# A change to a kernel

A Trainium2 kernel in raw Bass. Each change is traced through the code before it is run; then its result is given, and at the end why.

## The inputs

From the reference program:

~~~python
D_MODEL = 1024
BATCH = 1
SEQ = 512
DEPTH = 2
HEAD_DIM = 64
ATTN_W = D_MODEL // 2
N_Q_HEADS = ATTN_W // HEAD_DIM
N_KV_HEADS = N_Q_HEADS // 4
GQA_GROUP = N_Q_HEADS // N_KV_HEADS
KV_W = N_KV_HEADS * HEAD_DIM
CONV_W = D_MODEL // 4
CONV_HEADS = CONV_W // HEAD_DIM
CONV_K = 3
FFT_W = D_MODEL // 4
FFT_GROUP_DIM = 64
FFT_GROUPS = FFT_W // FFT_GROUP_DIM
MIX_W = ATTN_W + CONV_W + FFT_W
IN_SIZES = (ATTN_W, KV_W, KV_W, ATTN_W, CONV_W, CONV_W, CONV_W, CONV_W, FFT_W, FFT_W)
IN_W = sum(IN_SIZES)
GRID_W = 64
ROPE_THETA = 10000.0
ROPE_HALF = HEAD_DIM // 2
Q_BLOCK = 128
RMS_EPS = 1e-6
LN_EPS = 1e-5
DEEPNORM_ALPHA = (2 * DEPTH) ** 0.25
DEEPNORM_BETA = (8 * DEPTH) ** -0.25
ADA_SCALE = 0.1
N_EVEN = (DEPTH + 1) // 2
N_ODD = DEPTH // 2
D_FF = 2816
FFN_RES = 0.5
NORM_EPS = 1e-6
CHUNK = 64
CONV_W_2 = 4
GLA_HEADS = 4
GLA_DK = 64
GLA_DV = 128
GLA_LORA = 16
GLA_GATE_NORM = 16.0
GLA_QK = GLA_HEADS * GLA_DK
GLA_V = GLA_HEADS * GLA_DV
GDN_HEADS = 4
GDN_DK = 128
def setup_inputs(seed=0):
    out = dict(first_inputs(seed))
    for name, value in second_inputs(seed + 1).items():
        if name != "x":
            out[name + "_2"] = value
    return out
def setup_inputs(seed=0):
    import zlib
    import numpy as np
    out = dict(_drawn_inputs(seed))
    spreads = {}
    factors = {'b_ada': 4.133,
     'q_gain': 8.0,
     'k_gain': 8.0,
     'rwkv_a0_2': 3.509,
     'rwkv_k_k_2': 12.143,
     'rwkv_ln_w_2': 2.96,
     'rwkv_ln_b_2': 6.693,
     'lru_ba_2': 64.0,
     'lru_bx_2': 45.066,
     'lru_conv_b_2': 3.206}
    for name, (base, spread) in spreads.items():
        noise = np.random.default_rng([zlib.crc32(name.encode()), seed]).standard_normal(out[name].shape)
        drawn = base * np.exp(spread * noise) if base else spread * noise
        out[name] = __import__('jax').numpy.asarray(drawn.astype(out[name].dtype))
    for name, factor in factors.items():
        out[name] = (out[name] * factor).astype(out[name].dtype)
    return out
~~~

## The kernel

This version passes the check below. Parts that the changes do not touch are left out, as marked.

~~~python
from contextlib import ExitStack
import numpy as np
import concourse.bass as bass
from concourse import mybir
F32 = mybir.dt.float32
F32R = mybir.dt.float32r
ALU = mybir.AluOpType
ACT = mybir.ActivationFunctionType
AX_X = mybir.AxisListType.X
P = 128
D = 1024
T = 512
# ... lines 13 to 16 left out
CH = 64
NCH = T // CH
# ... lines 19 to 23 left out
RING_BANKS = 6
# ... lines 25 to 34 left out
GLR_ROW, DA_ROW, DB_ROW, EG_ROW, ED_ROW = 0, 32, 64, 0, 96
LX0, LY0, R0, RK0, RV0, WA0, GL0, N_ODD = 0, 4, 0, 4, 8, 12, 13, 22
U_LX, U_LY, U_WA, U_K, U_R, U_V, U_GL = 0, 4, 8, 9, 13, 17, 21
# ... lines 38 to 87 left out
    def signal(step=None):
# ... lines 89 to 98 left out
def write_program(nc, known, x_in, w_k, w_d0, w_d1, w_ada, vec_in, cst_in, small_in, dft_in, out):
    with ExitStack() as ctx:
# ... lines 101 to 116 left out
        GATE = sb("silu_gate", [P, 4, T])
        RSTD = sb("rstd", [P, 2, T])
        MOD = sb("modulation", [P, 2, 24])
        STAT = sb("softmax_stats", [P, 4, 32])
        LRUV = sb("lru_vectors", [P, 16])
        STATE = sb("state", [P, 4 * P])
        PS = [ctx.enter_context(nc.psum_tensor(f"bank{i}", [P, T], F32)) for i in range(8)]
# ... lines 124 to 128 left out
        tile_copied = sem("tile_copied")
# ... lines 130 to 133 left out
        pe_signal, pe_so_far, pe_done = step_counter("pe", sem("pe_steps"), known, seen)
        act_signal, act_so_far, act_done = step_counter("act", sem("act_steps"), known, seen)
        dve_signal, dve_so_far, dve_done = step_counter("dve", sem("dve_steps"), known, seen)
        def v(name, j=0):
            return VEC[:, VCOL[name] + j:VCOL[name] + j + 1]
# ... lines 139 to 141 left out
        def tile(i):
            return BIG[:, i, :]
        def by_tt(ap):
            return ap.rearrange("p (t c) -> p t c", t=TT)
        def by_chunk(ap):
            return ap.rearrange("p (n c) -> p n c", c=CH)
        def mask4(name):
            return cst(name).unsqueeze(1).broadcast_to([P, TT, P])
        def mask_chunks(name):
            return cst(name + "c").unsqueeze(1).broadcast_to([P, 4, CH])
        def col(tt, w=P):
            return slice(tt * w, tt * w + w)
        def loaded(u):
            return w_loaded[u % SLOTS], 16 * (u // SLOTS + 1)
        COUNT = {name: count for name, count, _ in STREAM}
        COPIED, n_copied = {}, 0
        for name, count, _ in STREAM:
# ... lines 159 to 161 left out
        def dense_bank(name, j):
            if name.startswith("firstout"):
                return PS[(1, 2, 3, 4, 5, 0)[j % 6]]
            if name == "mixout1":
                return PS[1 + j % 6]
# ... lines 167 to 173 stand in the diff
        def cumulated(j):
            return tile((12, 23)[j % 2])
        def probs(p, s):
            return GATE[:, s, :] if p % 2 else tile(22 + s)
        FFN_GROUPS = []
        for q, half in enumerate(HALVES):
# ... lines 180 to 183 left out
        def ffn_bank(*group):
            return PS[ffn_group(*group) % RING_BANKS]
# ... lines 186 to 195 left out
        INV = {"gdn": ([tile(i) for i in (17, 18, 19, 20)], [tile(i) for i in (41, 42, 43, 24)],
                       [tile(i) for i in (4, 5, 6, 7)], [tile(21), tile(12)], [tile(22), tile(23)])}
        KEYED = [tile(i) for i in (32, 33, 34, 35)]
# ... lines 199 to 205 stand in the diff
        def mask_heads(name):
            return cst(name + "c").unsqueeze(1).broadcast_to([P, 8, CH])
        def token_head(base, tt, r, j, s):
            return tile(base + j)[r:r + CH, tt * P + CH * s:tt * P + CH * s + CH]
# ... lines 210 to 213 left out
        def _(sp):
# ... lines 215 to 220 left out
            def load(u, kind, at):
                if u >= SLOTS:
                    sp.wait_ge(unit_split, u - SLOTS + 1)
                sp.dma_start(RING[:, u % SLOTS:u % SLOTS + 1, 0:WIDTH[kind]],
                             views[kind][:, at:at + 1, :]).then_inc(w_loaded[u % SLOTS], 16)
# ... lines 226 to 240 left out
        def _(pool):
            for l in range(DEPTH):
                pool.wait_ge(tile_copied, COPIED[f"first{l}"] + N_FIRST)
                pool.dma_start(BIG[:, 32:40, :], dft_in).then_inc(dft_in_s, 16)
        @block.tensor
        def _(pe):
            def mm(o, lhsT, rhs, start=True, stop=True):
                return pe.matmul(o, lhsT, rhs, start=start, stop=stop, skip_group_check=True)
            def step(ins, *name):
                ins.then_inc(*pe_signal(name if len(name) > 1 else name[0]))
# ... lines 251 to 292 left out
            def project(name):
                u0, c0 = UNIT0[name], COPIED[name]
                for j in range(LEAD):
                    if c0 + j >= RING_BANKS:
                        pe.wait_ge(tile_copied, c0 + j - RING_BANKS + 1)
                leading_units(u0, [dense_bank(name, j)[:] for j in range(LEAD)], name)
                for j in range(LEAD, COUNT[name]):
                    pe.wait_ge(unit_split, u0 + j + 1)
                    if c0 + j >= RING_BANKS:
                        pe.wait_ge(tile_copied, c0 + j - RING_BANKS + 1)
# ... lines 303 to 317 left out
            def token_major(name, t0, n, bank):
                for t in range(n):
                    pe.wait_ge(tile_copied, COPIED[name] + t0 + t + 1)
# ... lines 321 to 323 left out
            def first_block(l):
                name = f"first{l}"
                u0, c0 = UNIT0[name], COPIED[name]
                def part(j, a, b):
                    o, wh, wl = dense_bank(name, j)[:], WH[:, (u0 + j) % SPLIT, :], WL[:, (u0 + j) % SPLIT, :]
                    if a == 0:
                        pe.wait_ge(unit_split, u0 + j + 1)
                        if j >= FILLING + 2:
                            pe.wait_ge(tile_copied, c0 + j - 1)
                        elif FILLING > j >= 4:
                            pe.wait_ge(tile_copied, c0 + j - 3)
# ... lines 335 to 358 left out
                def fill(p, i):
                    at = 4 * p + i
# ... lines 361 to 375 left out
                def turn(p, s):
# ... lines 377 to 379 left out
                    else:
                        pe.wait_ge(tile_copied, c0 + FILLING)
# ... lines 382 to 393 left out
                def fourier_mix():
                    pe.wait_ge(consts_in, 64)
                    pe.wait_ge(tile_copied, c0 + FU0 + 1)
# ... lines 397 to 399 left out
                def fourier_features(tt):
                    if tt == 0:
                        pe.wait_ge(*act_done("fmix", l))
                    elif tt == 1:
                        pe.wait_ge(tile_copied, c0 + N_FIRST)
# ... lines 405 to 448 left out
                u0, c0 = UNIT0[name], COPIED[name]
# ... lines 450 to 464 left out
                for j in range(LEAD, KT):
                    pe.wait_ge(unit_split, u0 + j + 1)
                    if j >= 6:
                        pe.wait_ge(tile_copied, c0 + j - 5)
# ... lines 469 to 534 left out
            def linear_attention():
                m = "gla"
                pe.wait_ge(tile_copied, COPIED["mix0"] + N_EVEN)
# ... lines 538 to 576 left out
            def delta_rule():
# ... lines 578 to 621 left out
                for c in range(NCH):
                    r, tt = CH * (c % 2), c // 2
                    if c:
                        pe.wait_ge(*dve_done("dstate", c - 1))
                        for h in range(4):
                            ins = mm(PS[0][:, col(h)], INV[m][1][h][:, col(tt)], STATE[:, col(h)])
                        step(ins, "dws", c)
                        for h in range(4):
                            mm(PS[4 + h][:, col(c, CH)], STATE[:, col(h)], tile(13 + h)[:, col(c, CH)],
                               start=(c == 1), stop=False)
                    pe.wait_ge(*dve_done("dv", c))
                    if c < NCH - 1:
# ... lines 634 to 643 left out
            def odd_projection():
                name = "mix1"
                u0, c0 = UNIT0[name], COPIED[name]
                def part(j, a, b):
# ... lines 648 to 654 stand in the diff
                    if b == KT:
                        ins.then_inc(unit_used, 1)
                def lru_gates(j):
                    pe.wait_ge(*dve_done("lconv", j))
                    if j:
                        pe.wait_ge(*act_done("lgate", j - 1))
                    else:
                        pe.wait_ge(*act_done("sd", ("pre", name)))
                    mm(PS[6][:], SMALL[:, SCOL["lwa"] + j * P:SCOL["lwa"] + (j + 1) * P], tile(8 + j))
# ... lines 664 to 675 stand in the diff
                    step(ins, "kk2")
                def key_roots(j):
                    pe.wait_ge(*dve_done("krstd"))
                    if j >= 2:
                        pe.wait_ge(*dve_done("kk", j - 2))
                    step(mm(PS[6 + j % 2][:], cst("pick")[:, col(j)], tile(22)), "kroot", j)
# ... lines 682 to 702 stand in the diff
                    elif j == 18:
                        key_roots(2)
                        key_roots(3)
            def rwkv():
                def matrices(tt):
                    if tt:
                        pe.wait_ge(*dve_done("rmasked", tt - 1))
                    for bank, left in ((0, 28), (2, 4)):
                        for j in range(4):
                            for c in (2 * tt, 2 * tt + 1):
                                r = CH * (c % 2)
                                for s in range(2):
                                    f = slice(CH * s, CH * s + CH)
                                    ins = mm(PS[bank + s][r:r + CH, col(j)].rearrange("p (x c) -> p x c", x=2),
# ... lines 717 to 725 stand in the diff
                def each_matrix():
                    for j in range(4):
                        for s in range(2):
                            for r in (0, CH):
                                yield j, s, r, hc(2 * j + s)
                def key_values(tt):
                    pe.wait_ge(*act_done("rtok", tt, 0))
                    pe.wait_ge(*dve_done("raak", tt))
                    for j, s, r, h in each_matrix():
                        ins = mm(PS[4][r:r + CH, h], GATE[r:r + CH, tt, h], token_head(8, tt, r, j, s))
# ... lines 736 to 759 left out
                def solve(tt):
# ... lines 761 to 766 left out
                    if tt < 2:
                        pe.wait_ge(*act_done("rtok", 3, g))
# ... lines 769 to 780 left out
                def from_state(c):
# ... lines 782 to 785 left out
                    pe.wait_ge(*dve_done("rstate", c - 1))
# ... lines 787 to 821 left out
                def group_norm(tt, stage):
# ... lines 823 to 827 left out
                    elif stage == 1:
# ... lines 829 to 832 left out
                    elif stage == 2:
# ... lines 834 to 845 left out
                def leading(k):
# ... lines 847 to 853 left out
                    for j in range(LEAD):
                        ins = mm(dense_bank("mixout1", j)[:], WH[:, (u0 + j) % SPLIT, col(k)], H[:, KT + k, :],
# ... lines 856 to 867 stand in the diff
                    key_values(tt - 1)
                    tokens(tt)
# ... lines 870 to 891 left out
                for n in range(12):
# ... lines 893 to 895 left out
                    elif n % 3 == 1:
# ... lines 897 to 906 left out
                u0, c0 = UNIT0[name], COPIED[name]
                for j in range(LEAD, KT):
                    pe.wait_ge(unit_split, u0 + j + 1)
                    if j >= 6:
                        pe.wait_ge(tile_copied, c0 + j - 5)
                    elif j == 5:
# ... lines 913 to 938 left out
        def _(act):
            def a(o, i, func, *name, bias=0.0, scale=1.0, chain=True, accum=None):
                extra = {} if accum is None else {"accum_out": accum}
                ins = nc.scalar.activation(o, i, func, bias=bias, scale=scale, **extra)
                ins.then_inc(*act_signal((name if len(name) > 1 else name[0]) if name else None))
                if chain:
                    act.wait_ge(*act_so_far())
# ... lines 946 to 965 left out
            def project(name, dest=None, scale=None):
                u0, c0 = UNIT0[name], COPIED[name]
                for j in range(COUNT[name]):
                    if dest is not None:
# ... lines 970 to 972 left out
                        nc.scalar.activation(tile(dest + j), dense_bank(name, j)[:], ACT.Copy,
                                             scale=1.0 if scale is None else scale(j)).then_inc(tile_copied, 1)
# ... lines 975 to 991 left out
            def first_block(l):
                name = f"first{l}"
                u0, c0 = UNIT0[name], COPIED[name]
                def evict(j, func):
# ... lines 996 to 998 left out
                    nc.scalar.activation(tile(j), dense_bank(name, j)[:], func).then_inc(tile_copied, 1)
# ... lines 1000 to 1018 left out
                for p in range(PAIRS + 1):
# ... lines 1020 to 1029 left out
                    for s in range(2):
                        if p < PAIRS:
# ... lines 1032 to 1035 left out
                            a(probs(p, s), PS[2 * (p % 2) + s][:], ACT.Exp, "exp", l, p, s, bias=STAT[:, 1, w:w + 1],
                              scale=0.125, accum=STAT[:, 2, w:w + 1], chain=False)
# ... lines 1038 to 1082 left out
            def invert(m):
                lt, _, _, _, ps = INV[m[0]]
# ... lines 1085 to 1090 left out
            def linear_attention():
                act.wait_ge(tile_copied, COPIED["mix0"] + N_EVEN)
# ... lines 1093 to 1109 left out
            def delta_rule():
# ... lines 1111 to 1138 left out
                for h in range(4):
                    act.wait_ge(*pe_done("dtok", h))
                    for tt in range(TT):
                        c = tt * P + h
                        cols = tile(23)
                        a(tile(37 + h)[:, col(tt)], PS[h][:, col(tt)], ACT.Copy, scale=STAT[:, 1, 4 * tt + h:4 * tt + h + 1],
                          chain=False)
                        a(tile(29 + h)[:, col(tt)], PS[h][:, col(tt)], ACT.Copy,
                          scale=cols[:, c + ED_ROW:c + ED_ROW + 1], chain=False)
                    for tt in range(TT):
                        c = tt * P + h
                        last = dict(chain=False)
                        name = ("dtok", h) if tt == TT - 1 else ()
                        a(tile(8 + h)[:, col(tt)], PS[4 + h][:, col(tt)], ACT.Copy, *name,
                          scale=tile(23)[:, c + DB_ROW:c + DB_ROW + 1], **last)
# ... lines 1154 to 1161 left out
            def lru_lambda():
                a(LRUV[:, 0:4], v4("lam"), ACT.Abs)
                a(LRUV[:, 0:4], LRUV[:, 0:4], ACT.Exp, "lam", scale=-1.0, chain=False)
            def odd_projection():
                name = "mix1"
                u0, c0 = UNIT0[name], COPIED[name]
                def key_decays(j):
                    act.wait_ge(*dve_done("rcum", j))
                    a(tile(18 + j), cumulated(j), ACT.Exp, scale=DECAY, chain=False)
                    a(cumulated(j), cumulated(j), ACT.Exp, "rexp", j, scale=-DECAY, chain=False)
                def key_gain(j):
                    if j:
                        act.wait_ge(*dve_done("kgated", j - 1))
                    act.wait_ge(*act_done("rgate", j))
                    a(cst("sel"), tile(28 + j), ACT.Identity, "kgain", j, scale=v("ka", j), bias=ONE_LESS_KA[:, j:j + 1],
                      chain=False)
                for j in range(N_ODD):
                    if j > LEAD:
                        high(u0 + j + SPLIT)
                    act.wait_ge(tile_copied, c0 + j + 1)
                    if j < U_LY:
                        a(tile(8 + j), tile(LX0 + j), ACT.Identity, "lconv", j, scale=v("lconv", 12 + j),
                          bias=v("lconvb", j), chain=False)
                    elif j < U_WA:
                        a(GATE[:, j - U_LY, :], tile(LY0 + j - U_LY), ACT.Square, "gelu0", j - U_LY,
                          scale=float(np.sqrt(0.044715)), chain=False)
                    else:
                        if U_K <= j < U_R:
                            act.wait_ge(*dve_done("gelu", j - U_K))
                        elif j == U_R:
                            act.wait_ge(*dve_done("lmult0", 3))
                        elif j == U_V:
# ... lines 1194 to 1205 stand in the diff
                        for i in range(4):
# ... lines 1207 to 1234 stand in the diff
                    elif j >= 18:
                        if j == 18:
                            key_decays(1)
                        elif j >= 20:
# ... lines 1239 to 1242 left out
                for i in range(4):
                    act.wait_ge(*dve_done("ylru", i))
                    a(tile(Y_MIX[1][i]), GATE[:, i, :], ACT.Copy, "ylru", i, chain=False)
                act.wait_ge(*dve_done("shift", U_GL))
                a(tile(GL0), tile(GL0), ACT.Sigmoid, "gsig", chain=False)
            def rwkv():
                for tt in range(TT):
# ... lines 1250 to 1256 stand in the diff
                a(Z[3], PS[4][:], ACT.Copy, "rz", 3, chain=False)
                def output(tt):
                    act.wait_ge(*pe_done("ryc", 2 * tt + 1))
# ... lines 1260 to 1280 left out
                def deviation(tt):
                    act.wait_ge(*pe_done("gvar", tt))
                    a(tile(12)[:, P:2 * P], PS[0][:, 0:P], ACT.Sqrt, "gsd", tt, bias=v("epsg"), chain=False)
# ... lines 1284 to 1291 left out
                for k in range(4):
# ... lines 1293 to 1295 left out
                    elif k == 2:
# ... lines 1297 to 1342 left out
        def _(dve):
            ve = nc.vector
            def d(ins, *name, chain=True, pair=False):
                ins.then_inc(*dve_signal((name if len(name) > 1 else name[0]) if name else None))
                steps, value = dve_so_far()
                if pair:
                    dve.wait_ge(steps, value - 1)
                elif chain:
                    dve.wait_ge(steps, value)
            def stt(o, a, s, b, op0, op1):
                return ve.scalar_tensor_tensor(out=o, in0=a, scalar=s, in1=b, op0=op0, op1=op1)
# ... lines 1354 to 1436 left out
            def first_block(l):
                name = f"first{l}"
                u0, c0 = UNIT0[name], COPIED[name]
# ... lines 1440 to 1450 left out
                for j in range(FILLING):
                    low(u0 + j + SPLIT)
                    if K0 <= j < V0:
                        dve.wait_ge(tile_copied, c0 + j + 1)
# ... lines 1455 to 1470 left out
                def conv(j, part):
                    u, y, w = GATE[:, 3, :], tile(CU[j]), 6 * l + j
                    if part == 0:
                        dve.wait_ge(tile_copied, c0 + CB[j] + 1)
# ... lines 1475 to 1511 left out
            def residual(l):
                for k in range(KT):
                    dve.wait_ge(tile_copied, COPIED[f"firstout{l}"] + k + 1)
                    d(stt(X[:, k, :], X[:, k, :], ALPHA, tile(24 + k), ALU.mult, ALU.add), "res", l, k, chain=False)
                    low(UNIT0[f"firstout{l}"] + k + SPLIT)
            def project_scaled(name):
                u0, c0 = UNIT0[name], COPIED[name]
                for j in range(COUNT[name]):
                    dve.wait_ge(unit_used, u0 + j + 1)
                    ve.tensor_tensor(tile(j), dense_bank(name, j)[:], RSTD[:, 1, :], ALU.mult).then_inc(tile_copied, 1)
# ... lines 1522 to 1562 left out
            def invert(m):
                lt, xs, xts, nts, _ = INV[m[0]]
# ... lines 1565 to 1590 left out
            def linear_attention():
                dve.wait_ge(tile_copied, COPIED["mix0"] + N_EVEN)
# ... lines 1593 to 1604 left out
                for j in range(2):
                    dve.wait_ge(*pe_done("kv", j))
                    for c in range(NCH - 1):
                        kv = PS[4 + 2 * j + c // 4][:, col(c % 4)]
                        last = ("states",) if j == 1 and c == NCH - 2 else ()
# ... lines 1610 to 1620 left out
            def delta_rule():
# ... lines 1622 to 1668 left out
                for c in range(NCH):
# ... lines 1670 to 1675 left out
                    if c < NCH - 1:
                        dve.wait_ge(*pe_done("dupd", c))
                        if c == 0:
                            d(ve.tensor_copy(STATE[:], PS[1][:]), "dstate", c)
                        else:
                            for h in range(4):
                                d(stt(STATE[:, col(h)], STATE[:, col(h)], tile(33 + h)[:, c * CH + CH - 1:c * CH + CH],
                                      PS[1][:, col(h)], ALU.mult, ALU.add), *(("dstate", c) if h == 3 else ()),
                                  chain=(h == 3))
                head_norms("gdn", 4, Y_MIX[0][4:], v("gdnn"), DZ0)
            def lru_lambda():
                dve.wait_ge(*act_done("lam"))
                z, s, s2, acc = (LRUV[:, 4 * i:4 * i + 4] for i in range(4))
                d(ve.tensor_scalar(s, z, 2.0, None, ALU.add))
# ... lines 1690 to 1692 left out
                d(ve.tensor_scalar(acc, s2, 1 / 17, 1 / 15, ALU.mult, ALU.add))
                for n in (13, 11, 9, 7, 5, 3, 1):
                    d(ve.tensor_tensor(acc, acc, s2, ALU.mult))
                    d(ve.tensor_scalar(acc, acc, 1 / n, None, ALU.add))
                d(ve.tensor_tensor(acc, acc, s, ALU.mult))
                d(ve.tensor_scalar(z, v4("lam"), -1.0, 0.0, ALU.mult, ALU.max))
                d(stt(z, acc, 2.0, z, ALU.mult, ALU.add))
                d(ve.tensor_scalar(LRUV[:, 8:12], z, -8.0, None, ALU.mult))
                d(ve.tensor_scalar(LRUV[:, 12:16], z, 8.0, None, ALU.mult), "lam")
            def odd_projection():
                name = "mix1"
                u0, c0 = UNIT0[name], COPIED[name]
                mu = VEC[:, VCOL["mu"]:VCOL["mu"] + 14]
                d(ve.tensor_scalar(KEPT[:, 0:14], mu, -1.0, 1.0, ALU.mult, ALU.add), chain=False)
                d(ve.tensor_scalar(ONE_LESS_KA[:, 0:4], v4("ka"), -1.0, 1.0, ALU.mult, ALU.add))
                def lru_conv(j):
                    dve.wait_ge(*act_done("lconv", j))
                    for lag in range(1, 4):
                        x, y = tile(LX0 + j), tile(8 + j)
                        d(stt(y[:, lag:T], x[:, 0:T - lag], v("lconv", 4 * (3 - lag) + j), y[:, lag:T],
                              ALU.mult, ALU.add), *(("lconv", j) if lag == 3 else ()))
                def gelu_inner(j):
                    dve.wait_ge(*act_done("gelu0", j))
                    g = GATE[:, j, :]
                    d(stt(g, g, 1.0, tile(LY0 + j), ALU.add, ALU.mult), "gelu0", j, chain=False)
# ... lines 1718 to 1729 stand in the diff
                    d(ve.tensor_tensor(m, m, tile(14 + j), ALU.mult))
                    d(ve.tensor_tensor(m, m, tile(8 + j), ALU.mult))
                    d(ve.tensor_tensor_scan(tile(14 + j), tile(18 + j), m, 0.0, ALU.mult, ALU.add), "lscan", j, chain=False)
                def lru_out(j):
# ... lines 1734 to 1740 stand in the diff
                    d(stt(tile(t)[:, 1:T], raw(j)[:, 0:T - 1], v("mu", t), tile(t)[:, 1:T], ALU.mult, ALU.add),
                      "shift", j, chain=False)
                def cumulate(j):
                    dve.wait_ge(*act_done("rgate", j))
                    dve.wait_ge(*pe_done("rlora", 3))
                    dve.wait_ge(*pe_done("kk2"))
                    if j >= 2:
                        dve.wait_ge(*dve_done("rkb", j - 2))
                    d(ve.tensor_tensor_scan(cumulated(j), cst("reset"), tile(18 + j), 0.0, ALU.mult, ALU.add), "rcum", j,
                      chain=False)
                def unit_keys(j):
                    dve.wait_ge(*pe_done("kroot", j))
                    d(stt(tile(24 + j), tile(RK0 + j), v("kk", j), PS[6 + j % 2][:], ALU.mult, ALU.mult), "kk", j, chain=False)
                def decayed(j):
                    k, r, kk, b = tile(RK0 + j), tile(R0 + j), tile(24 + j), tile(28 + j)
# ... lines 1756 to 1760 left out
                    d(stt(tile(14 + j), r, v("rk", j), k, ALU.mult, ALU.mult), "bonus0", j, chain=False)
                    dve.wait_ge(*act_done("rexp", j))
                    d(ve.tensor_copy(STAT[:, 2, 8 * j:8 * j + 8], by_chunk(e)[:, :, CH - 1]), chain=False)
                    kc, ec = by_chunk(kk), by_chunk(e)
                    d(stt(kc[:, :, 1:CH], kc[:, :, 1:CH], -1.0, ec[:, :, 0:CH - 1], ALU.mult, ALU.mult), chain=False)
# ... lines 1766 to 1768 left out
                    d(ve.tensor_tensor(k, k, inverse, ALU.mult), "rkb", j, chain=False)
                for j in range(N_ODD):
                    dve.wait_ge(unit_used, u0 + j + 1)
                    if j < U_WA:
                        o = tile(j)
                    else:
                        o = raw(j)
                        if j >= U_WA + 2:
                            dve.wait_ge(*dve_done("shift", j - 2))
# ... lines 1778 to 1801 stand in the diff
                    elif j == 18:
                        unit_keys(0)
                        unit_keys(1)
                        decayed(0)
                    elif j == 19:
                        cumulate(2)
                        unit_keys(2)
                        unit_keys(3)
                        decayed(1)
                    elif j >= 20:
# ... lines 1812 to 1830 stand in the diff
                    def masked(o, bank, x, name, *step):
                        x4 = PS[bank].rearrange("p (j x c) -> p j x c", j=4, x=2)[:, :, x, :]
                        d(ve.tensor_tensor(o, x4, mask_chunks(name), ALU.mult), *step, chain=False)
                    for s in range(2):
# ... lines 1835 to 1840 stand in the diff
                        masked(BIG[:, 4:8, at], 2 + s, 0, "incl", *(("rmasked", tt) if s else ()))
                def level_mask(tt, b):
# ... lines 1843 to 1845 left out
                def start_inverse(tt):
# ... lines 1847 to 1851 left out
                    d(ve.tensor_tensor(by_head(XT[g]), by_head(NT[g]), mask_heads("ident"), ALU.add), "xt", tt, 0,
                      chain=False)
                def first_level(tt):
# ... lines 1855 to 1858 left out
                    d(ve.tensor_tensor(by_head(XS[g]), by_head(PS[2 * g][:]), mask_heads("ident"), ALU.add), "xs", tt, 0,
# ... lines 1860 to 1864 left out
                def update(tt, b):
                    g = tt % 2
                    if b < LEVELS - 1:
                        dve.wait_ge(*pe_done("xs", tt, b))
                        dve.wait_ge(*dve_done("xs", tt, b - 1))
                        d(ve.tensor_tensor(XS[g], XS[g], PS[2 * g][:], ALU.add), "xs", tt, b, chain=False)
                    dve.wait_ge(*pe_done("xt", tt, b))
                    dve.wait_ge(*dve_done("xt", tt, b - 1))
                    d(ve.tensor_tensor(XT[g], XT[g], PS[2 * g + 1][:], ALU.add), "xt", tt, b, chain=False)
                def add_state(c):
# ... lines 1875 to 1879 left out
                    for s in range(2):
                        z = Z[tt][r, 256 * s:256 * s + 256]
                        d(ve.tensor_tensor(z, z, PS[4 + s][r, 0:256], ALU.add), *(("ruc", c) if s else ()), chain=False)
                def new_state(c):
# ... lines 1884 to 1893 stand in the diff
                                           decay.broadcast_to([P, 4, CH]), ALU.mult))
                for half in range(2):
# ... lines 1896 to 1915 left out
                def group_norm(tt, stage):
# ... lines 1917 to 1920 left out
                    elif stage == 1:
                        dve.wait_ge(*act_done("gsd", tt))
                        d(ve.reciprocal(tile(12)[:, 0:P], tile(12)[:, P:2 * P]), "grstd", tt, chain=False)
                    elif stage == 2:
                        dve.wait_ge(*pe_done("gpick", tt))
                        dve.wait_ge(*dve_done("gcentred", tt))
                        for j in range(4):
                            x = tile(j)[:, col(tt)]
                            d(stt(x, x, v("lnw", j), PS[0][:, col(j)], ALU.mult, ALU.mult),
                              *(("gscaled", tt) if j == 3 else ()), chain=(j == 3))
                        for j in range(4):
                            x = tile(j)[:, col(tt)]
                            d(stt(x, x, v("lnbb", j), tile(14 + j)[:, col(tt)], ALU.add, ALU.add), chain=(j == 3))
# ... lines 1934 to 1976 left out
            for i in range(DEPTH):
# ... lines 1978 to 1989 left out
                for k in range(KT):
                    dve.wait_ge(tile_copied, COPIED[f"mixout{i}"] + k + 1)
# ... lines 1992 to 2005 left out
def _weights(a):
# ... lines 2007 to 2015 left out
    def ffn(i, j):
        at = 0
# ... lines 2018 to 2086 left out
def _constants():
# ... lines 2088 to 2138 left out
    scale = 1.0 / np.sqrt(T * 64.0)
# ... lines 2140 to 2142 left out
def kernel(**inputs):
# ... lines 2144 to 2163 left out
    _, known = program({})
    nc, _ = program(known)
# ... lines 2166 to 2168 left out
~~~

## The check

Each version is built for the chip and then run in the instruction-level simulator with its race detector on. The run must end, and the outputs must be finite and agree with the reference within bounds. A version can fail by a data race, a semaphore race, a deadlock, NaN or inf, wrong values, a read of memory that it has not written, or a refusal by the build. The simulator fills memory that was never written with NaN and refuses most reads of bytes that still belong to an earlier tile.

## Change 1, to the kernel above

~~~diff
--- before.py
+++ after.py
@@ -167,7 +167,7 @@
             if name.startswith("first"):
                 return PS[2 + j % 4] if j < FILLING else PS[6 + j % 2]
             if name == "mix1":
-                return PS[j % RING_BANKS]
+                return PS[j if j < RING_BANKS else (j - RING_BANKS) % 4]
             return PS[(COPIED[name] + j) % RING_BANKS]
         def raw(j):
             return (cst("cos"), cst("sin"))[j % 2]
@@ -199,7 +199,7 @@
         Z = [tile(40), tile(41), cst("sin"), cst("sel")]
         XS, XT = [tile(12), tile(22)], [tile(23), cst("cos")]
         NT, NXS = [GATE[:, 0, :], GATE[:, 1, :]], [GATE[:, 2, :], GATE[:, 3, :]]
-        TOKENS = (8, 36, 18, 24)
+        TOKENS = ((8, 8), (28, 36), (4, 18), (24, 24))
         KEPT, ONE_LESS_KA = MOD[:, 0, :], MOD[:, 1, :]
         def by_head(ap):
             return ap.rearrange("p (h c) -> p h c", c=CH)
@@ -648,7 +648,9 @@
                     o, wh, wl = dense_bank(name, j)[:], WH[:, (u0 + j) % SPLIT, :], WL[:, (u0 + j) % SPLIT, :]
                     if a == 0:
                         pe.wait_ge(unit_split, u0 + j + 1)
-                        if j >= RING_BANKS:
+                        if j >= RING_BANKS + 4:
+                            pe.wait_ge(tile_copied, c0 + j - 3)
+                        elif j >= RING_BANKS:
                             pe.wait_ge(tile_copied, c0 + j - RING_BANKS + 1)
                     for k in range(a, b):
                         ins = product(o, wh[:, col(k)], wl[:, col(k)], H[:, k, :], H[:, KT + k, :], k == 0, k == KT - 1)
@@ -664,12 +666,15 @@
                     step(mm(PS[7][:], SMALL[:, SCOL["lwx"] + j * P:SCOL["lwx"] + (j + 1) * P], tile(8 + j)), "lgate", j)
                 def low_rank(j):
                     pe.wait_ge(*act_done("wtanh"))
-                    pe.wait_ge(*(act_done("rgate", j - 1) if j else act_done("lgate", 3)))
+                    if j:
+                        pe.wait_ge(*act_done("rgate", j - 1))
+                    else:
+                        pe.wait_ge(tile_copied, c0 + RING_BANKS)
                     wa2 = SMALL[:, SCOL["wa2"]:SCOL["wa2"] + 4 * P]
-                    mm(PS[6][:], wa2[0:64, col(j)], tile(WA0)[0:64, :])
-                    step(mm(PS[7][:], wa2[64:128, col(j)], tile(WA0)[64:128, :]), "rlora", j)
+                    mm(PS[4][:], wa2[0:64, col(j)], tile(WA0)[0:64, :])
+                    step(mm(PS[5][:], wa2[64:128, col(j)], tile(WA0)[64:128, :]), "rlora", j)
                 def key_squares():
-                    pe.wait_ge(*act_done("rgate", 3))
+                    pe.wait_ge(*act_done("lgate", 3))
                     for j in range(4):
                         pe.wait_ge(*act_done("kksq", j))
                         ins = mm(PS[6][32 * j:32 * j + 32, :], cst("blk1")[:, 32:96:2], tile(22 + j))
@@ -682,21 +687,23 @@
                 leading_units(u0, [dense_bank(name, j)[:] for j in range(LEAD)], name)
                 for j in range(LEAD, N_ODD):
                     part(j, 0, 4)
-                    if j == 14:
+                    if j == 9:
+                        lru_gates(3)
+                    elif j == 16:
                         low_rank(1)
-                    elif j == 15:
+                    elif j == 17:
                         low_rank(3)
                     part(j, 4, KT)
                     if j == LEAD:
                         rms_of(("pre", name), tile(0), dve_done("sum", name))
-                    if 3 < j <= 7:
-                        lru_gates(j - 4)
-                    elif j == 13:
+                    if 6 <= j <= 8:
+                        lru_gates(j - 6)
+                    elif j == 14:
+                        key_squares()
+                    elif j == 15:
                         low_rank(0)
-                    elif j == 14:
+                    elif j == 16:
                         low_rank(2)
-                    elif j == 15:
-                        key_squares()
                     elif j == 17:
                         key_roots(0)
                         key_roots(1)
@@ -717,9 +724,11 @@
                                              tile(left + j)[f, col(c, CH)], BIG[f, j:j + 25:24, col(c, CH)])
                         step(ins, "rmat", tt, left)
                 def tokens(tt):
-                    for q, base in enumerate(TOKENS):
+                    for q, (base, _) in enumerate(TOKENS):
                         if tt:
                             pe.wait_ge(*(act_done("rtok", tt - 1, q) if q else act_done("rz", tt - 1)))
+                        else:
+                            pe.wait_ge(*dve_done("bonus", q))
                         for j in range(4):
                             ins = pe.transpose(PS[4 + q][:, col(j)], tile(base + j)[:, col(tt)], cst("ident"))
                         step(ins, "rtok", tt, q)
@@ -856,12 +865,11 @@
                                  start=False, stop=(k == KT - 1))
                         if k == KT - 1:
                             ins.then_inc(unit_used, 1)
-                pe.wait_ge(*dve_done("rkb", 3))
-                matrices(0)
                 for j in range(4):
                     pe.wait_ge(*dve_done("bonus0", j))
                     step(mm(PS[4 + j][:], cst("blk1"), tile(14 + j)), "bonus", j)
-                pe.wait_ge(*dve_done("rprep"))
+                pe.wait_ge(*dve_done("rkb", 3))
+                matrices(0)
                 tokens(0)
                 for tt in range(1, TT):
                     matrices(tt)
@@ -1194,12 +1202,18 @@
                             act.wait_ge(*dve_done("lscan", 3))
                         a(tile(SHIFTED[j]), raw(j), ACT.Copy, "kept", j, scale=KEPT[:, SHIFTED[j]:SHIFTED[j] + 1],
                           chain=False)
-                    if 5 <= j <= 8:
-                        i = j - 5
-                        act.wait_ge(*pe_done("lgate", i))
-                        a(tile(i), PS[6][:], ACT.Sigmoid, bias=v("lba", i), chain=False)
-                        a(tile(14 + i), PS[7][:], ACT.Sigmoid, "lgate", i, bias=v("lbx", i), chain=(j == 8))
+                    if 7 <= j <= 9:
+                        for i in ((0,), (1,), (2, 3))[j - 7]:
+                            act.wait_ge(*pe_done("lgate", i))
+                            a(tile(i), PS[6][:], ACT.Sigmoid, bias=v("lba", i), chain=False)
+                            a(tile(14 + i), PS[7][:], ACT.Sigmoid, "lgate", i, bias=v("lbx", i), chain=(j == 9))
                     if j == 8:
+                        for i in range(4):
+                            act.wait_ge(*dve_done("gelu0", i))
+                            a(GATE[:, i, :], GATE[:, i, :], ACT.Sigmoid, "gelu", i, scale=float(np.sqrt(8 / np.pi)), chain=False)
+                    if j == 10:
+                        act.wait_ge(*dve_done("shift", U_WA))
+                        a(tile(WA0)[0:64], tile(WA0)[0:64], ACT.Tanh, "wtanh", chain=False)
                         act.wait_ge(*dve_done("lam"))
                         for i in range(4):
                             a(tile(18 + i), tile(i), ACT.Exp, "la", i, scale=LRUV[:, 8 + i:9 + i], chain=False)
@@ -1207,28 +1221,26 @@
                             act.wait_ge(*act_done("la", i))
                             a(tile(i), tile(i), ACT.Tanh, "ltanh", i, scale=LRUV[:, 12 + i:13 + i], chain=False)
                             a(tile(26 + i), tile(18 + i), ACT.Square, "lsq", i, chain=False)
-                        for i in range(4):
-                            act.wait_ge(*dve_done("gelu0", i))
-                            a(GATE[:, i, :], GATE[:, i, :], ACT.Tanh, "gelu", i, scale=float(np.sqrt(2 / np.pi)), chain=False)
-                    if j == 9:
-                        act.wait_ge(*dve_done("shift", U_WA))
-                        a(tile(WA0)[0:64], tile(WA0)[0:64], ACT.Tanh, "wtanh", chain=False)
+                    if j == 12:
                         for i in range(4):
                             act.wait_ge(*dve_done("lmult0", i))
+                            a(tile(26 + i), tile(26 + i), ACT.Relu, "lrelu", i, chain=False)
+                        for i in range(4):
+                            act.wait_ge(*act_done("lrelu", i))
                             a(tile(26 + i), tile(26 + i), ACT.Sqrt, "lmult", i, chain=False)
-                    if 10 <= j <= 13:
-                        i = j - 10
+                    if 11 <= j <= 14:
+                        i = j - 11
                         act.wait_ge(*dve_done("shift", U_K + i))
                         a(tile(22 + i), tile(RK0 + i), ACT.Square, "kksq", i, scale=v("kk", i), chain=False)
-                    if j in (13, 14):
-                        act.wait_ge(*dve_done("lscan", 3))
-                        for i in (2 * j - 26, 2 * j - 25):
-                            act.wait_ge(*pe_done("rlora", i))
-                            a(tile(18 + i), PS[6][:], ACT.Sigmoid, bias=v("w0", i), chain=False)
-                            a(tile(28 + i), PS[7][:], ACT.Sigmoid, "rgate", i, bias=v("a0", i), chain=False)
-                    if j == 15:
+                    if j == 14:
                         act.wait_ge(*pe_done("kk2"))
                         a(tile(22), PS[6][:], ACT.Sqrt, "kksd", bias=v("eps6"), chain=False)
+                    if j in (15, 16):
+                        act.wait_ge(*dve_done("lscan", 3))
+                        for i in (2 * j - 30, 2 * j - 29):
+                            act.wait_ge(*pe_done("rlora", i))
+                            a(tile(18 + i), PS[4][:], ACT.Sigmoid, bias=v("w0", i), chain=False)
+                            a(tile(28 + i), PS[5][:], ACT.Sigmoid, "rgate", i, bias=v("a0", i), chain=False)
                     if j == 17:
                         key_decays(0)
                         key_gain(0)
@@ -1250,7 +1262,7 @@
                     if tt:
                         act.wait_ge(*pe_done("rz", tt - 1))
                         a(Z[tt - 1], PS[4][:], ACT.Copy, "rz", tt - 1, chain=False)
-                    for q, base in enumerate(TOKENS):
+                    for q, (_, base) in enumerate(TOKENS):
                         act.wait_ge(*pe_done("rtok", tt, q))
                         a(BIG[:, base:base + 4, col(tt)], by_tt(PS[4 + q][:]), ACT.Copy, "rtok", tt, q, chain=False)
                 act.wait_ge(*pe_done("rz", 3))
@@ -1718,12 +1730,11 @@
                 def gelu_outer(j):
                     dve.wait_ge(*act_done("gelu", j))
                     g = GATE[:, j, :]
-                    d(stt(g, g, 1.0, tile(LY0 + j), ALU.add, ALU.mult), "gelu", j, chain=False)
+                    d(ve.tensor_tensor(g, g, tile(LY0 + j), ALU.mult), "gelu", j, chain=False)
                 def lru_root(j):
                     dve.wait_ge(*act_done("lsq", j))
                     m = tile(26 + j)
-                    d(stt(m, m, 1.0, tile(j), ALU.add, ALU.mult))
-                    d(ve.tensor_scalar(m, m, 0.0, None, ALU.max), "lmult0", j, chain=False)
+                    d(stt(m, m, 1.0, tile(j), ALU.add, ALU.mult), "lmult0", j, chain=False)
                 def lru_scan(j):
                     dve.wait_ge(*act_done("lmult", j))
                     m = tile(26 + j)
@@ -1734,7 +1745,7 @@
                     dve.wait_ge(*dve_done("lscan", j))
                     dve.wait_ge(*dve_done("gelu", j))
                     g = GATE[:, j, :]
-                    d(stt(g, tile(14 + j), 0.5, g, ALU.mult, ALU.mult), "ylru", j, chain=False)
+                    d(ve.tensor_tensor(g, tile(14 + j), g, ALU.mult), "ylru", j, chain=False)
                 def shift(j):
                     dve.wait_ge(*act_done("kept", j))
                     t = SHIFTED[j]
@@ -1778,24 +1789,29 @@
                     ve.tensor_tensor(o, dense_bank(name, j)[:], RSTD[:, 1, :], ALU.mult).then_inc(tile_copied, 1)
                     if j > LEAD:
                         low(u0 + j + SPLIT)
-                    if 1 <= j <= 4:
-                        lru_conv(j - 1)
-                    if 5 <= j <= 8:
-                        gelu_inner(j - 5)
+                    if 4 <= j <= 7:
+                        lru_conv(j - 4)
+                    if j in (7, 8):
+                        gelu_inner(2 * j - 14)
+                        gelu_inner(2 * j - 13)
                     if j > U_WA:
                         shift(j - 1)
                     if j == 9:
                         for i in range(4):
                             gelu_outer(i)
+                    if j == 11:
+                        for i in range(4):
                             lru_root(i)
-                    if 10 <= j <= 13:
-                        lru_scan(j - 10)
-                    if j in (14, 15):
-                        lru_out(2 * j - 28)
-                        lru_out(2 * j - 27)
-                    if j == 16:
+                    if j in (13, 14):
+                        lru_scan(2 * j - 26)
+                        lru_scan(2 * j - 25)
+                    if j == 15:
                         dve.wait_ge(*act_done("kksd"))
                         d(ve.reciprocal(tile(22), tile(22)), "krstd", chain=False)
+                    if j in (15, 16):
+                        lru_out(2 * j - 30)
+                        lru_out(2 * j - 29)
+                    if j == 16:
                         cumulate(0)
                     elif j == 17:
                         cumulate(1)
@@ -1812,19 +1828,11 @@
                         if j == 20:
                             cumulate(3)
                         decayed(j - 18)
-                last = STAT[:, 2, :].rearrange("p (j c) -> p j c", c=NCH)
                 for j in range(4):
-                    dve.wait_ge(*dve_done("rkb", j))
                     dve.wait_ge(*pe_done("bonus", j))
-                    d(ve.tensor_tensor(tile(14 + j), PS[4 + j][:], tile(RV0 + j), ALU.mult), chain=False)
-                for j in range(4):
-                    at = last[:, j, :].unsqueeze(2).broadcast_to([P, NCH, CH])
-                    d(ve.tensor_tensor(by_chunk(tile(36 + j)), by_chunk(tile(28 + j)), at, ALU.mult), chain=False)
-                    d(ve.tensor_tensor(by_chunk(tile(18 + j)), by_chunk(tile(RK0 + j)), at, ALU.mult),
-                      *(("rprep",) if j == 3 else ()), chain=False)
+                    d(ve.tensor_tensor(tile(14 + j), PS[4 + j][:], tile(RV0 + j), ALU.mult), "bonus", j, chain=False)
                 shift(U_GL)
                 dve.wait_ge(*act_done("ylru", 3))
-                dve.wait_ge(*dve_done("rprep"))
             def rwkv():
                 for tt in range(TT):
                     dve.wait_ge(*pe_done("rmat", tt, 4))
@@ -1835,6 +1843,7 @@
                         masked(by_head(GATE[:, tt, 256 * s:256 * s + 256]), 2 + s, 1, "strict", *(("raak", tt) if s else ()))
                     for s in range(2):
                         masked(by_head(KEYED[tt][:, 256 * s:256 * s + 256]), s, 1, "strict")
+                    dve.wait_ge(*pe_done("rtok", tt, 2))
                     for s in range(2):
                         at = slice(tt * P + CH * s, tt * P + CH * s + CH)
                         masked(BIG[:, 28:32, at], s, 0, "incl")
@@ -1884,10 +1893,14 @@
                     if c == NCH - 1:
                         return
                     dve.wait_ge(*pe_done("rupd", c))
-                    if c == 0:
-                        d(ve.tensor_copy(STATE[:, 0:256], PS[6][:, 0:256]), "rstate", c)
-                    else:
-                        d(ve.tensor_tensor(STATE[:, 0:256], STATE[:, 256:512], PS[6][:, 0:256], ALU.add), "rstate", c)
+                    for j in range(4):
+                        o, last = STATE[:, col(j, CH)], STAT[:, 2, 8 * j + c:8 * j + c + 1]
+                        named = ("rstate", c) if j == 3 else ()
+                        if c == 0:
+                            d(ve.tensor_scalar(o, PS[6][:, col(j, CH)], last, None, ALU.mult), *named, chain=(j == 3))
+                        else:
+                            d(stt(o, PS[6][:, col(j, CH)], last, STATE[:, 256 + j * CH:256 + j * CH + CH], ALU.mult, ALU.add),
+                              *named, chain=(j == 3))
                     if c < NCH - 2:
                         decay = STAT[:, 2, :].rearrange("p (j c) -> p j c", c=NCH)[:, :, c + 1:c + 2]
                         d(ve.tensor_tensor(by_head(STATE[:, 256:512]), by_head(STATE[:, 0:256]),
~~~

### Trace

1. Hunks in diff order.
- `dense_bank("mix1", j)`: j < 6 takes bank j; later j takes banks 0 to 3 in turn, so banks 4 and 5 leave the ring after j = 5.
- `TOKENS`: becomes (source, destination) pairs over tiles 8, 28→36, 4→18, 24.
- `part`: new `tile_copied` threshold for j ≥ 10.
- `low_rank`: moves to banks 4 and 5, with a `tile_copied` wait for j = 0; `key_squares` waits on `lgate` 3.
- PE schedule: `lru_gates`, `low_rank` and `key_squares` move to other trips.
- `tokens`, `rwkv` on PE: waits on `bonus`; the bonus matmuls move before `matrices(0)`.
- ACT odd loop: trips for `lgate`, `gelu`, `wtanh`, `la`, `lmult`, `kksq`, `kksd`, `rgate` move; Relu is added.
- DVE: gelu as a sigmoid product, clamp removed, no 0.5, trips moved, `rprep` removed, `rtok` wait added, `new_state` scales by `last`.

2. Ring arithmetic. j = 6, 7, 8, 9 give banks 0, 1, 2, 3; j = 10 gives 0; j = 21 gives 15 % 4 = 3. For j = 6 the wait is `c0 + 1`, so tile 0 has left bank 0. For j = 10 it is `c0 + 7`, so tile 6 has left bank 0. For j = 21 it is `c0 + 18`, so tile 17 has left bank 3. Each wait names the previous user of the bank.

3. Do banks 4 and 5 still hold projection results when `low_rank(0)` writes? It waits for `tile_copied >= c0 + RING_BANKS`, which is `c0 + 6`: tiles 0 to 5 copied. Later calls wait on `rgate` j-1, the second ACT read, and ACT is strict FIFO.

4. PE schedule for the gates. `if 6 <= j <= 8: lru_gates(j - 6)` puts gates 0, 1, 2 after `part(6, 4, KT)`, `part(7, 4, KT)`, `part(8, 4, KT)`. `if j == 9: lru_gates(3)` sits between `part(9, 0, 4)` and `part(9, 4, KT)`.
Each call waits on `dve_done("lconv", j)` and, for j > 0, on `act_done("lgate", j - 1)`.
DVE trips 4 to 7 run `lru_conv(j - 4)`, so `lconv` 0 to 3 are given in trips 4 to 7. These need ACT `lconv` 0 to 3 from ACT trips 0 to 3. Those waits are met.

5. ACT side. Trip j has `act.wait_ge(tile_copied, c0 + j + 1)` before its gates. Then `for i in ((0,), (1,), (2, 3))[j - 7]` gives `lgate` 0 at trip 7, 1 at trip 8, and both 2 and 3 at trip 9.
- `lru_gates(1)`, after PE part 7, needs `lgate` 0 from ACT trip 7, which needs tile 7. Part 7 is complete, so DVE can copy it.
- `lru_gates(2)`, after part 8, needs `lgate` 1 from ACT trip 8, which needs tile 8. Part 8 is complete.
- `lru_gates(3)`, in the middle of PE trip 9, needs `lgate` 2 from ACT trip 9, which waits for `tile_copied >= c0 + 10` before its gates.

6. Can `tile_copied` reach `c0 + 10` by then? In this projection DVE raises it by one per tile, after `dve.wait_ge(unit_used, u0 + j + 1)`. For tile 9 that is `unit_used >= u0 + 10`.
PE raises `unit_used` only at `if b == KT: ins.then_inc(unit_used, 1)`. `part(9, 0, 4)` has b = 4, while KT = 8 (D / P), so the tenth increment belongs to `part(9, 4, KT)`. That call stands behind `lru_gates(3)` in PE's program.

7. The cycle: PE waits for ACT `lgate` 2; ACT, at trip 9, waits for unit 9's last matmul, in `high(u0 + 9 + SPLIT)` and so before its wait for tile 9; DVE, at trip 9, waits for unit 9's last matmul too; that matmul is queued behind PE's wait. The semaphore wait stands in PE's own stream. The Trainium skill's PSUM page says matmuls start and complete in program order, so `part(9, 4, KT)` cannot pass the gate matmul that carries the wait.

8. Could another signal satisfy the wait? `act_done("lgate", 2)` names the step count reached by the activation signalled as `"lgate", 2`. ACT's count grows only with its own instructions, and ACT is blocked before that one. `high(u0 + j + SPLIT)` comes before the `tile_copied` wait and gives no gate result. No printed line supplies a release.

9. Is the same pattern safe elsewhere? `low_rank(1)` in the middle of trip 16 waits on `rgate` 0, given at ACT trip 15 (2·15 − 30 = 0). `low_rank(3)` in the middle of trip 17 waits on `rgate` 2, given at ACT trip 16. Both ACT trips are one lower than the PE trip, so neither closes a cycle. The gate at trip 9 lacks that margin: it would need ACT trip 8 or lower.

10. Does anything fail before trip 9? DVE trips 7 and 8 call `gelu_inner(0..3)`, needing ACT `gelu0` from trips 4 to 7. ACT trip 8 waits for `gelu0` 3 from DVE trip 8, which is fed by tile 8. These close. Sigmoid with scale sqrt(8/π) equals the former half of 1 + tanh with sqrt(2/π), so dropping both the `1.0` and the 0.5 is consistent.

11. Later places, briefly. The new Relu on ACT replaces the DVE max before Sqrt, and its `lrelu` wait orders it. DVE overwrites tiles 4 to 7 and 28 to 31 after `pe_done("rtok", tt, 2)`, which covers transposes q = 0 to 2, the readers of tiles 28 to 31 and 4 to 7. `new_state` multiplies the update by `STAT[:, 2, 8 * j + c]`, the column the removed `last` view supplied, so the scale moves from keys to state rows. The scalar is a [P, 1] SBUF operand and there is one PSUM tensor input, which is legal for VectorE.

12. Weighing: the cycle of steps 5 to 7 depends on fixed program positions, not on timing, and occurs on every schedule, at trip 9 of the odd projection. No earlier fault was found in printed lines. The forecast is a deadlock among PE, ACT and DVE, with PE stopped at `lru_gates(3)`.

Verdict before the run: it deadlocks (chance of passing: 3 in 100).

### Result

The version deadlocked.

~~~text
DeadlockException: Deadlock detected!
simulate(): machine quiescent with 39 timeline(s) still parked — deadlock:
  core 0 I-10795: parked on SemWait { wait: SyncWait { sync_type: semaphore, id: 115, ant_name: Some("act_steps"), wait_mode: sem_ge_imm, wait_value: Some(694), wait_reg: None }, receive_overhead_ns: 29 }
  core 0 I-17608: parked on SemWait { wait: SyncWait { sync_type: semaphore, id: 106, ant_name: Some("unit_used"), wait_mode: sem_ge_imm, wait_value: Some(335), wait_reg: None }, receive_overhead_ns: 8 }
~~~

## Trying a fix

Steps 5 to 7 found it. The `act_steps` wait for 694 is likely PE's for `lgate` 2, and the `unit_used` wait for 335 likely one for unit 9. A repair can give `lgate` 2 at ACT trip 8; PE's placement then stays.

~~~diff
--- before.py
+++ after.py
@@ -1204,5 +1204,5 @@
                           chain=False)
                     if 7 <= j <= 9:
-                        for i in ((0,), (1,), (2, 3))[j - 7]:
+                        for i in ((0,), (1, 2), (3,))[j - 7]:
                             act.wait_ge(*pe_done("lgate", i))
                             a(tile(i), PS[6][:], ACT.Sigmoid, bias=v("lba", i), chain=False)
~~~

ACT trip 8 now waits for gates 1 and 2, which follow PE parts 7 and 8, so `lru_gates(3)` gets `lgate` 2 without tile 9. The chained wait at trip 9 still covers gate 3 and everything before it. The new order gives ACT trip 8 a wait on PE after part 8, which closes. The larger risk is a race or wrong value in the later hunks, which the deadlock hid. Chance of passing: 83 in 100.

The patched version passed the check.

The pass confirms that `((0,), (1, 2), (3,))` breaks the cycle in the simulator; the patched version was not run on a chip. The patch cures the fault by placement. It gives up having `lgate` 2 in scalar trip 9, so the gelu activations of trip 8 now stand behind gate 2. No later hunk was tested alone. Placing `lru_gates(3)` behind `part(9, 4, KT)` would break the same cycle (not run).

## Why change 1 failed

A result needed between `part(j, 0, 4)` and `part(j, 4, KT)` must come from a scalar trip below j, because trip j waits for tile j before it gives such a result.

Before the change every gate stood after `part(j, 4, KT)`, so the tile that its scalar trip needed was already complete.

The rule comes from the code's waits and program order. Nothing in it depends on the simulator, so a chip would hang too (not run).

The trace in hindsight. The forecast was right, and steps 5 to 7 decided it. Recounted, the values hold: copies `c0 + 10`, units `u0 + 10`, KT = 8, and margins of one trip for `low_rank(1)` and `low_rank(3)`.

One detail of step 1 is false: it lists `gelu` among the ACT trips that move, but `gelu` stands under `if j == 8` both before and after the change; only its place within that trip, its function and its scale change. The verdict does not rest on it.

Step 6 is too wide in saying that PE raises `unit_used` only at `if b == KT`: `leading` also raises it, at `if k == KT - 1`. For unit 9 of `mix1` the increment is the one at `if b == KT`, so the cycle stands.

The parked waits name semaphores and values, but no tile or step, so matching 694 and 335 to `lgate` 2 and unit 9 is an inference. The patch, which moves only `lgate` 2 to an earlier trip and passes, bears out step 8's finding that nothing else releases the wait. Step 11's token and state changes stand unaltered in the patched version, so the simulator accepts them; that settles nothing about the chip.

To carry over. When a consumer is moved between the two halves of a split accumulation, check that the step it waits for comes from a trip that does not need the second half; compare the trip numbers on each engine.
